# A change to a kernel

A Trainium2 kernel in Tile for eight cores. Each change is traced through the code before it is run; then its result is given, and at the end why.

## The inputs

From the reference program:

~~~python
D_MODEL = 1024
BATCH = 1
SEQ = 1024
DEPTH = 1
DEC_BATCH = 1
DEC_SEQ = 1024
PAST_LEN = 128
HEAD_DIM = 64
HEADS_PER_GROUP = 4
ATTN_PATTERNS = ((128, 1), (512, 4), (2048, 16))
N_ATTN_HEADS = HEADS_PER_GROUP * len(ATTN_PATTERNS)
ATTN_WIDTH = N_ATTN_HEADS * HEAD_DIM
ATTN_OUT_WIDTH = HEADS_PER_GROUP * HEAD_DIM
ROPE_DIM = HEAD_DIM // 4
ROPE_THETA = 500000.0
POOL_WINDOWS = (2, 4, 8, 16)
POOL_WIDTH = D_MODEL // 2
POOL_GROUP = POOL_WIDTH // len(POOL_WINDOWS)
IN_WIDTH = POOL_WIDTH + 3 * ATTN_WIDTH
D_FF = -(-8 * D_MODEL // (3 * 256)) * 256
BLOCK_Q = 64
NORM_EPS = 1e-6
kernel_name = "gated_pool_dilated_attn_encoder"
_drawn_inputs = setup_float32
def setup_float32(seed: int = 0) -> dict:
    key = jax.random.key(0)
    ks = jax.random.split(key, 18)
    f32 = jnp.float32
    def dense(k, shape, fan_in):
        return jax.random.normal(k, shape, f32) * (fan_in ** -0.5)
    def gain(k, shape):
        return 1.0 + 0.05 * jax.random.normal(k, shape, f32)
    return {
        "x_prompt": jax.random.normal(ks[0], (BATCH, SEQ, D_MODEL), f32),
        "x_sample": jax.random.normal(ks[1], (DEC_BATCH, DEC_SEQ, D_MODEL), f32),
        "norm_mix": gain(ks[2], (DEPTH, D_MODEL)),
        "w_in": dense(ks[3], (DEPTH, D_MODEL, IN_WIDTH), D_MODEL),
        "pool_maps": dense(ks[4], (DEPTH, len(POOL_WINDOWS), POOL_GROUP, POOL_GROUP), POOL_GROUP),
        "pool_scale": gain(ks[5], (DEPTH, POOL_WIDTH)),
        "w_up_pool": dense(ks[6], (DEPTH, POOL_WIDTH, D_MODEL), POOL_WIDTH),
        "w_up_attn": dense(ks[7], (DEPTH, ATTN_OUT_WIDTH, D_MODEL), ATTN_OUT_WIDTH),
        "w_gate": dense(ks[8], (DEPTH, D_MODEL, 2 * D_MODEL), D_MODEL),
        "b_gate": 0.02 * jax.random.normal(ks[9], (DEPTH, 2 * D_MODEL), f32),
        "w_out": dense(ks[10], (DEPTH, D_MODEL, D_MODEL), D_MODEL),
        "norm_ffn": gain(ks[11], (DEPTH, D_MODEL)),
        "w_ffn_gate": dense(ks[12], (DEPTH, D_MODEL, D_FF), D_MODEL),
        "w_ffn_up": dense(ks[13], (DEPTH, D_MODEL, D_FF), D_MODEL),
        "w_ffn_down": dense(ks[14], (DEPTH, D_FF, D_MODEL), D_FF),
        "norm_final": gain(ks[15], (D_MODEL,)),
    }
def setup_float32(seed=0):
    import zlib
    import numpy as np
    out = dict(_drawn_inputs(seed))
    spreads = {}
    factors = {'b_gate': 8.0}
    for name, (base, spread) in spreads.items():
        noise = np.random.default_rng([zlib.crc32(name.encode()), seed]).standard_normal(out[name].shape)
        drawn = base * np.exp(spread * noise) if base else spread * noise
        out[name] = __import__('jax').numpy.asarray(drawn.astype(out[name].dtype))
    for name, factor in factors.items():
        out[name] = (out[name] * factor).astype(out[name].dtype)
    return out
def setup_inputs():
    return {k: jnp.asarray(v).astype(jnp.bfloat16) for k, v in setup_float32(0).items()}
~~~

## The kernel

This version passes the check below.

~~~python
import numpy as np
import ml_dtypes
import concourse.bass as bass
from concourse import mybir
from concourse.kernels.custom_comms.mesh import tile_mesh_alltoall_device
from concourse.libnrt import PhysicalAddress, get_dma_mask_from_physical, logical_to_physical_core_id
BF = mybir.dt.bfloat16
F32 = mybir.dt.float32
ACT = mybir.ActivationFunctionType
ALU = mybir.AluOpType
GROUPS = [list(range(8))]
EPS = 1e-6
NEG = -1e30
def input_shard_spec():
    return {}
def _tables():
    half = 8
    inv = (500000.0 ** (-np.arange(half, dtype=np.float32) / half)).astype(np.float32)
    ang = np.arange(1024, dtype=np.float32)[:, None] * inv[None, :]
    cos, sin = np.cos(ang).T, np.sin(ang).T
    c = np.ones((128, 1024), np.float32)
    s = np.zeros((128, 1024), np.float32)
    rot = np.zeros((128, 128), np.float32)
    for b in (0, 64):
        c[b : b + 8] = cos
        c[b + 8 : b + 16] = cos
        s[b : b + 8] = sin
        s[b + 8 : b + 16] = sin
        for e in range(8):
            rot[b + e + 8, b + e] = -1.0
            rot[b + e, b + e + 8] = 1.0
    q = np.arange(128)[:, None]
    k = np.arange(256)[None, :]
    mid = np.where((k >= q) & (k <= q + 128), 0.0, NEG)
    first = np.where(np.abs(k - q) <= 64, 0.0, NEG)
    last = np.where(np.abs(k - 128 - q) <= 64, 0.0, NEG)
    k2 = np.arange(128)[None, :]
    m2 = np.where((q % 2) == (k2 % 2), 0.0, NEG)
    ident = np.eye(128)
    pos = np.arange(1024)
    icnt = np.zeros((4, 1024), np.float32)
    for i, w in enumerate((2, 4, 8, 16)):
        lo = np.clip(pos - w // 2, 0, 1024)
        hi = np.clip(pos + w // 2, 0, 1024)
        icnt[i] = 1.0 / (hi - lo).astype(np.float32)
    bf = ml_dtypes.bfloat16
    return (
        ident.astype(bf),
        np.concatenate([rot, mid, first, last, m2], axis=1).astype(bf),
        np.concatenate([c, s], axis=1)[[*range(16), *range(64, 80)]].astype(bf),
        icnt,
    )
def kernel(tc, ins, outs):
    nc = tc.nc
    E = mybir.EngineType
    pid = nc.partition_id(engines=[E.SP, E.DVE])
    with tc.manual_schedule(engines={E.PE, E.SP, E.Activation, E.DVE, E.Pool}):
        _body(tc, nc, pid, ins, outs)
def _body(tc, nc, pid, ins, outs):
    hh = pid & 3
    seq = pid >> 2
    idn_np, pack_np, cs_np, icnt_np = _tables()
    idn_d = nc.inline_tensor(idn_np)
    pack_d = nc.inline_tensor(pack_np)
    cs_d = nc.inline_tensor(cs_np)
    icnt_d = nc.inline_tensor(icnt_np)
    w_in = ins["w_in"][0]
    xs_d = (ins["x_prompt"][0], ins["x_sample"][0])
    with (
        tc.sbuf_pool(name="const", bufs=1) as cp,
        tc.sbuf_pool(name="act", bufs=1) as ap,
        tc.sbuf_pool(name="work", bufs=2) as wp,
        tc.sbuf_pool(name="wring", bufs=1) as rp,
        tc.tile_pool(name="dram", bufs=1, space=bass.MemoryType.DRAM) as dp,
        tc.psum_pool(name="ps", bufs=1) as pp,
    ):
        def bank(tag, dt=F32, shape=(128, 512)):
            return pp.tile(list(shape), dt, name="ps" + tag, tag=tag, bufs=2)
        def wtile(nm):
            return rp.tile([128, 4096], BF, name=nm, tag="wring", bufs=7)
        e_ctx = tc.sbuf_pool(name="early", bufs=1)
        ep = e_ctx.__enter__()
        warm = cp.tile([128, 1], F32, name="warm")
        nc.vector.memset(warm[:], 0.0)
        wz = cp.tile([128, 256], BF, name="wz")
        nc.vector.memset(wz[:], 0.0)
        x_seq = [ep.tile([128, 2, 1024], BF, name=f"x_seq{i}", tag=f"X{i}") for i in range(4)]
        vrow = [cp.tile([n, 128], BF, name=f"vrow{n}") for n in (128, 24)]
        nc.vector.memset(vrow[0][:], 0.0)
        idn = cp.tile([128, 128], BF, name="idn")
        nc.scalar.dma_start(idn[:], idn_d[:, :])
        nc.scalar.dma_start(vrow[0][0:8, :], ins["norm_mix"][0].rearrange("(m p) -> m p", p=128))
        ident = idn[:, 0:128]
        nc.scalar.activation(warm[:], warm[:], ACT.Exp)
        def load_x(*tiles):
            def go(x):
                for i in tiles:
                    nc.sync.dma_start(x_seq[i // 2][:, i % 2, :], x[128 * i : 128 * i + 128, :])
            with tc.If(seq < 1) as arm:
                go(xs_d[0])
            with arm.Else():
                go(xs_d[1])
        load_x(0, 1)
        wqkv = ep.tile([128, 8, 9, 64], BF, name="wqkv", tag="W")
        wq_src = w_in[:, 512:2816].rearrange(
            "(kt p) (t g hd e) -> p kt t g (hd e)", p=128, t=3, g=3, hd=4
        )
        col = hh * 64
        def wq_load(eng, sl, t, g):
            eng.dma_start(wqkv[:, :, sl, :], wq_src[:, :, t, g, bass.ds(col, 64)])
        for g in range(2):
            wq_load(nc.sync, 6 + g, 2, g)
        nc.gpsimd.dma_start(vrow[1][0:8, :], ins["norm_ffn"][0].rearrange("(m p) -> m p", p=128))
        nc.gpsimd.dma_start(vrow[1][8:24, :], ins["b_gate"][0].rearrange("(m p) -> m p", p=128))
        load_x(2)
        wq_load(nc.sync, 8, 2, 2)
        load_x(*range(3, 8))
        wq_load(nc.sync, 2, 0, 2)
        wq_load(nc.sync, 3, 1, 2)
        pack = cp.tile([128, 1024], BF, name="pack")
        nc.sync.dma_start(pack[:], pack_d[:, :])
        rotm = pack[:, 0:128]
        m_mid, m_first, m_last = (pack[:, 128 + 256 * i : 384 + 256 * i] for i in range(3))
        m2 = pack[:, 896:1024]
        cs = ep.tile([128, 2048], BF, name="cs")
        nc.gpsimd.memset(cs[:, 0:1024], 1.0)
        nc.gpsimd.memset(cs[:, 1024:2048], 0.0)
        for k in range(2):
            nc.sync.dma_start(cs[64 * k : 64 * k + 16, :], cs_d[16 * k : 16 * k + 16, :])
        wq_load(nc.sync, 0, 0, 0)
        wq_load(nc.sync, 1, 0, 1)
        wq_load(nc.sync, 4, 1, 0)
        wq_load(nc.sync, 5, 1, 1)
        xo = ap.tile([128, 2, 1024], BF, name="xo")
        for a in range(2):
            nc.sync.dma_start(xo[:, a, :], xs_d[a][bass.ds(pid * 128, 128), :])
        wpool = ep.tile([128, 8, 128], BF, name="wpool")
        nc.sync.dma_start(
            wpool[:],
            w_in.rearrange("(kt p) c -> p kt c", p=128)[:, :, bass.ds(hh * 128, 128)],
        )
        icnt = ep.tile([128, 1024], F32, name="icnt")
        nc.sync.dma_start(icnt[:], icnt_d[bass.ds(hh, 1), :].partition_broadcast(128))
        pmap = ep.tile([128, 128], BF, name="pmap")
        nc.sync.dma_start(
            pmap[:],
            ins["pool_maps"][0].rearrange("g c d -> (g c) d")[bass.ds(hh * 128, 128), :],
        )
        pscale = cp.tile([128, 1], BF, name="pscale")
        nc.sync.dma_start(
            pscale[:], ins["pool_scale"].rearrange("o (c u) -> (o c) u", u=1)[bass.ds(hh * 128, 128), :]
        )
        wg_src = ins["w_gate"][0].rearrange("(kt p) c -> p kt c", p=128)
        wg, wo = [], []
        def load_wg(i):
            t = wtile("wg")
            nc.sync.dma_start(
                t[:].rearrange("p (kt c) -> p kt c", kt=8), wg_src[:, :, 512 * i : 512 * i + 512]
            )
            wg.append(t)
        wo_src = ins["w_out"][0].rearrange("(kt p) c -> p kt c", p=128)
        def load_wo(i):
            t = wtile("wo")
            nc.sync.dma_start(
                t[:].rearrange("p (kt c) -> p kt c", kt=8), wo_src[:, :, 512 * i : 512 * i + 512]
            )
            wo.append(t)
        wua = ap.tile([128, 2, 1024], BF, name="wua")
        gfin = cp.tile([128, 1024], BF, name="gfin")
        load_wg(0)
        load_wg(1)
        neghalf = cp.tile([128, 1], F32, name="neghalf")
        nc.gpsimd.memset(neghalf[:], -0.5)
        def rstd(ss_ap, out=None):
            v = wp.tile([128, 1], F32, name="rv", tag="rv", bufs=4)
            r = wp.tile([128, 1], F32, name="rr", tag="rr", bufs=4)[:] if out is None else out
            nc.gpsimd.tensor_scalar(v[:], ss_ap, 1.0 / 1024, EPS, op0=ALU.mult, op1=ALU.add)
            nc.gpsimd.tensor_tensor(r, v[:], neghalf[:], op=ALU.pow)
            return r
        def sumsq(x_ap, dst):
            junk = wp.tile([128, 1024], BF, name="junk", tag="junk", bufs=1)
            nc.scalar.activation(junk[:, 0 : x_ap.shape[1]], x_ap, ACT.Square, accum_out=dst)
        def scaled(x_ap, r):
            d = wp.tile([128, 1024], BF, name="xn", tag="xn", bufs=1)
            nc.vector.tensor_scalar(d[:], x_ap, r, None, op0=ALU.mult)
            return d
        def scaled_T(d, gx, dst, mid=None, tags="AA"):
            for q in range(2):
                if q and mid:
                    mid()
                ps = bank(tags[q], BF, (128, 4, 128))
                for kt in range(4):
                    c0 = 128 * (4 * q + kt)
                    nc.tensor.transpose(ps[:, kt, :], d[:, c0 : c0 + 128], ident)
                nc.vector.tensor_tensor(
                    dst[:, 4 * q : 4 * q + 4, :], ps[:], gx[:, 4 * q : 4 * q + 4, :], op=ALU.mult
                )
        hT = ep.tile([128, 8, 1024], BF, name="hT")
        hO = ap.tile([128, 8, 256], BF, name="hO")
        vtok = ep.tile([128, 8, 3, 64], BF, name="vtok")
        vd = dp.tile([1024, 3, 64], BF, name="vd")
        ss_all = cp.tile([128, 12], F32, name="ss_all")
        gfT = cp.tile([128, 8], BF, name="gfT")
        bgh_t = cp.tile([128, 16], F32, name="bgh")
        bgh = bgh_t[:]
        q01 = ep.tile([128, 1024], BF, name="q01")
        k0, k1, k2 = (ep.tile([128, 1024], BF, name=f"k{g}") for g in range(3))
        q2 = ep.tile([128, 1024], BF, name="q2")
        rn = cp.tile([128, 8], F32, name="rn")
        rb = cp.tile([128, 8], BF, name="rb")
        rrow = ep.tile([128, 1024], BF, name="rrow")
        def norm_start(i, eng=nc.scalar):
            ss = ss_all[:, i : i + 1]
            if i >= 8:
                sumsq(xo[:, i - 8, :], ss)
                return xo[:, i - 8, :], rstd(ss)
            src = x_seq[i // 2][:, i % 2, :]
            if eng is nc.scalar:
                sumsq(src, ss)
            else:
                junk = wp.tile([128, 1024], BF, name="junk0", tag="xn", bufs=1)
                nc.vector.tensor_tensor_reduce(
                    junk[:], src, src, scale=1.0, scalar=0.0, op0=ALU.mult, op1=ALU.add, accum_out=ss
                )
            rstd(ss, rn[:, i : i + 1])
        def x_T(i):
            scaled_T(x_seq[i // 2][:, i % 2, :], gmx, hT[:, :, i * 128 : i * 128 + 128], None, "AC")
        def rstd_row(hf):
            ps = bank("MB"[hf])
            for j in range(4):
                nc.tensor.matmul(
                    ps[:, 128 * j : 128 * j + 128], lhsT=rb[:, 4 * hf + j : 4 * hf + j + 1].to_broadcast([128, 128]),
                    rhs=ident, start=True, stop=True,
                )
            nc.scalar.copy(rrow[:, 512 * hf : 512 * hf + 512], ps[:])
        def rstd_bf(hf):
            nc.gpsimd.tensor_copy(rb[:, 4 * hf : 4 * hf + 4], rn[:, 4 * hf : 4 * hf + 4])
        def scale_tables(hf):
            sl = slice(512 * hf, 512 * hf + 512)
            for c0 in (0, 1024):
                t = cs[:, c0 + 512 * hf : c0 + 512 * hf + 512]
                nc.vector.tensor_tensor(t, t, rrow[:, sl], op=ALU.mult)
        def v_mm(pv, i, c0, c1):
            for kt in range(8):
                nc.tensor.matmul(
                    pv[:, c0:c1], lhsT=hT[:, kt, i * 128 : i * 128 + 128],
                    rhs=wqkv[:, kt, 6:9, :].rearrange("p g e -> p (g e)")[:, c0:c1],
                    start=kt == 0, stop=kt == 7,
                )
        def v_out(pv, i):
            nc.scalar.activation(
                vtok[:, i], pv[:, 0:192].rearrange("p (g e) -> p g e", g=3), ACT.Copy, scale=rn[:, i : i + 1]
            )
        def vproj(i, tag="B"):
            pv = bank(tag)
            v_mm(pv, i, 0, 192)
            v_out(pv, i)
        rope_pending = []
        def qk_mm(hf, c):
            s0 = (0, 4, 2)[c]
            sl = slice(512 * hf, 512 * hf + 512)
            ps = bank("M")
            for kt in range(8):
                nc.tensor.matmul(
                    ps[:], lhsT=wqkv[:, kt, s0 : s0 + 2, :].rearrange("p a e -> p (a e)"), rhs=hT[:, kt, sl],
                    start=kt == 0, stop=kt == 7,
                )
            qb = ep.tile([128, 512], BF, name="qb", tag="qb", bufs=2)
            nc.scalar.copy(qb[:], ps[:])
            rope_pending.append((hf, c, qb))
        def rope():
            hf, c, qb = rope_pending.pop(0)
            sl = slice(512 * hf, 512 * hf + 512)
            pr = bank("C")
            nc.tensor.matmul(pr[:], lhsT=rotm, rhs=qb[:], start=True, stop=True)
            t1 = ep.tile([128, 512], BF, name="t1", tag="t1", bufs=2)
            t2 = ep.tile([128, 512], BF, name="t2", tag="t2", bufs=2)
            nc.vector.tensor_tensor(t1[:], qb[:], cs[:, sl], op=ALU.mult)
            nc.vector.tensor_tensor(t2[:], pr[:], cs[:, 1024 + 512 * hf : 1536 + 512 * hf], op=ALU.mult)
            q = (q01, None, q2)[c]
            if q:
                nc.vector.tensor_tensor(q[:, sl], t1[:], t2[:], op=ALU.add)
            if c == 1:
                nc.vector.tensor_tensor(k0[0:64, sl], t1[0:64], t2[0:64], op=ALU.add)
                nc.vector.tensor_tensor(k1[64:128, sl], t1[64:128], t2[64:128], op=ALU.add)
            if c == 2:
                nc.vector.tensor_tensor(k2[0:64, sl], t1[64:128], t2[64:128], op=ALU.add)
        vflat = vd[:].rearrange("n g e -> n (g e)")
        def vstore(hf):
            nc.sync.dma_start(
                vflat[512 * hf : 512 * hf + 512, :].rearrange("(t p) c -> p t c", p=128),
                vtok[:, 4 * hf : 4 * hf + 4].rearrange("p t g e -> p t (g e)"),
            )
        ones = ep.tile([128, 512], BF, name="ones")
        wps = bank("M")
        def spin(n):
            for _ in range(n):
                nc.tensor.matmul(wps[:, 0:256], lhsT=wz[:, 0:128], rhs=wz[:], start=True, stop=True)
        spin(10)
        gmx = ep.tile([128, 8, 128], BF, name="gmx")
        for q in range(2):
            ps = bank("C", F32, (128, 4, 128))
            nc.tensor.matmul(
                ps[:], lhsT=vrow[0][:], rhs=ident[:, 4 * q : 4 * q + 4].unsqueeze(2).to_broadcast([128, 4, 128]),
                start=True, stop=True,
            )
            if q:
                nc.scalar.copy(gmx[:, 4:8], ps[:])
            else:
                nc.vector.tensor_copy(gmx[:, 0:4], ps[:])
        def zero(k, rows):
            nc.gpsimd.memset(k[rows, :], 0.0)
        zero(k2, slice(64, 128))
        norm_start(0)
        norm_start(1)
        zero(k0, slice(64, 128))
        zero(k1, slice(0, 64))
        spin(3)
        x_T(0)
        spin(1)
        x_T(1)
        spin(3)
        pvs = [bank("B") for _ in range(2)]
        for g in range(2):
            for i in range(2):
                v_mm(pvs[i], i, 64 * g, 64 * g + 64)
        norm_start(2)
        x_T(2)
        for i in range(2):
            v_mm(pvs[i], i, 128, 192)
        for i in range(2):
            v_out(pvs[i], i)
        norm_start(3)
        rstd_bf(0)
        vproj(2, "M")
        x_T(3)
        norm_start(4)
        x_T(4)
        vproj(3)
        x_T(5)
        norm_start(5, nc.vector)
        vstore(0)
        norm_start(6)
        vproj(4)
        x_T(6)
        vproj(5)
        norm_start(7)
        rstd_bf(1)
        nc.gpsimd.memset(ones[:], 1.0)
        qk_mm(0, 2)
        rstd_row(0)
        scale_tables(0)
        x_T(7)
        vproj(6)
        rope()
        qk_mm(0, 0)
        vproj(7)
        st = [norm_start(8)]
        rope()
        qk_mm(0, 1)
        gps = bank("A", BF, (128, 1024))
        nc.tensor.transpose(gps[:, 0:24], vrow[1][:], ident[0:24, 0:24])
        nc.vector.tensor_copy(gfT[:], gps[:, 0:8])
        nc.vector.tensor_scalar(bgh, gps[:, 8:24], 0.5, None, op0=ALU.mult)
        rstd_row(1)
        scale_tables(1)
        st.append(norm_start(9))
        vstore(1)
        load_wg(2)
        v0 = ep.tile([128, 7, 64], BF, name="v0")
        nc.gpsimd.tensor_copy(v0[0:64], vtok[64:128, 0:7, 0, :])
        nc.gpsimd.tensor_copy(v0[64:128], vtok[0:64, 1:8, 0, :])
        v2 = ep.tile([128, 8, 64], BF, name="v2")
        nc.sync.dma_start(v2[:], vd[:, 2, :].rearrange("(i c) e -> i c e", c=8))
        v1 = ep.tile([128, 4, 2, 64], BF, name="v1")
        for b in range(2):
            nc.sync.dma_start(
                v1[:, :, b, :], vd[512 * b : 512 * b + 512, 1, :].rearrange("(p r) e -> p r e", r=4)
            )
        load_wg(3)
        wup = wtile("wup")
        nc.sync.dma_start(
            wup[:].rearrange("p (kt c) -> p kt c", kt=4),
            ins["w_up_pool"][0].rearrange("(kt p) c -> p kt c", p=128),
        )
        nc.sync.dma_start(wua[:], ins["w_up_attn"][0].rearrange("(kt p) c -> p kt c", p=128))
        load_wo(0)
        load_wo(1)
        xn = scaled(*st[0])
        qk_mm(1, 2)
        rope()
        st.pop(0)
        scaled_T(xn, gmx, hO[:, :, 0:128])
        xn = scaled(*st[0])
        qk_mm(1, 0)
        rope()
        st.pop(0)
        scaled_T(xn, gmx, hO[:, :, 128:256])
        qk_mm(1, 1)
        rope()
        u = ep.tile([128, 1024], F32, name="u", tag="X1")
        cum = ep.tile([128, 1048], F32, name="cum", tag="X0")
        nc.vector.memset(cum[:, 0:9], 0.0)
        pscale_f = cp.tile([128, 1], F32, name="pscale_f")
        nc.vector.tensor_copy(pscale_f[:], pscale[:])
        def pool_mm(hf):
            ps = bank("M")
            for kt in range(8):
                nc.tensor.matmul(
                    ps[:], lhsT=wpool[:, kt, :], rhs=hT[:, kt, 512 * hf : 512 * hf + 512],
                    start=kt == 0, stop=kt == 7,
                )
            sl = slice(512 * hf, 512 * hf + 512)
            nc.vector.tensor_tensor(u[:, sl], ps[:], rrow[:, sl], op=ALU.mult)
        def pool_scan(hf):
            nc.vector.tensor_tensor_scan(
                cum[:, 9 + 512 * hf : 521 + 512 * hf], ones[:], u[:, 512 * hf : 512 * hf + 512],
                initial=0.0 if hf == 0 else cum[:, 520:521], op0=ALU.mult, op1=ALU.add,
            )
        w2 = nc.s_assert_within(
            ((hh & 1) + 1) * (((hh >> 1) * 3) + 1), 1, 8,
            skip_runtime_bounds_check_because="a power of two picked by two bits of the core index",
        )
        w2c = nc.s_assert_within(8 - w2, 0, 7, skip_runtime_bounds_check_because="w2 is 1 to 8")
        df = ep.tile([128, 1024], F32, name="df", tag="X2")
        pooled = ep.tile([128, 1024], BF, name="pooled")
        def pool_tail():
            nc.vector.tensor_copy(cum[:, 1033:1041], cum[:, 1032:1033].to_broadcast([128, 8]))
        def pool_diff(hf):
            sl = slice(512 * hf, 512 * hf + 512)
            nc.vector.tensor_tensor(
                df[:, sl], cum[:, bass.ds(w2 + (8 + 512 * hf), 512)], cum[:, bass.ds(w2c + 512 * hf, 512)],
                op=ALU.subtract,
            )
        def pool_mean(hf):
            sl = slice(512 * hf, 512 * hf + 512)
            nc.gpsimd.tensor_tensor(df[:, sl], df[:, sl], icnt[:, sl], op=ALU.mult)
        def pool_sub(hf):
            sl = slice(512 * hf, 512 * hf + 512)
            nc.gpsimd.tensor_tensor(pooled[:, sl], df[:, sl], u[:, sl], op=ALU.subtract)
        mixp = ep.tile([128, 8, 128], BF, name="mixp")
        def pool_map(hf):
            ps = bank("C")
            nc.tensor.matmul(ps[:], lhsT=pmap[:], rhs=pooled[:, 512 * hf : 512 * hf + 512], start=True, stop=True)
            nc.scalar.activation(
                mixp[:, 4 * hf : 4 * hf + 4, :].rearrange("p t c -> p (t c)"), ps[:], ACT.Copy, scale=pscale_f[:]
            )
        th = ap.tile([128, 16, 256], BF, name="th")
        ga = ap.tile([128, 8, 256], BF, name="ga")
        pmx = ap.tile([128, 8, 128], BF, name="pmx")
        def gate_half(m, hf, tag="M"):
            wv = wg[m // 4][:].rearrange("p (kt c) -> p kt c", kt=8)
            if hf == 0:
                gate_ps[0] = bank(tag)
            ps = gate_ps[0]
            for kt in range(4 * hf, 4 * hf + 4):
                nc.tensor.matmul(
                    ps[:, 0:256], lhsT=wv[:, kt, 128 * (m % 4) : 128 * (m % 4) + 128], rhs=hO[:, kt, :],
                    start=kt == 0, stop=kt == 7,
                )
            if hf:
                nc.scalar.activation(th[:, m, :], ps[:, 0:256], ACT.Tanh, bias=bgh[:, m : m + 1], scale=0.5)
        gate_ps = [None]
        def gate(m, tag="M"):
            gate_half(m, 0, tag)
            gate_half(m, 1, tag)
        def a_up(m, tag="M"):
            wupv = wup[:].rearrange("p (kt c) -> p kt c", kt=4)
            pmv = pmx[:].rearrange("p (a g) t -> p g a t", a=2)
            ps = bank(tag)
            for kt in range(4):
                nc.tensor.matmul(
                    ps[:, 0:256], lhsT=wupv[:, kt, 128 * m : 128 * m + 128], rhs=pmv[:, kt],
                    start=kt == 0, stop=kt == 3,
                )
            nc.scalar.copy(ga[:, m, :], ps[:, 0:256])
        def plus_one(m0, m1):
            nc.gpsimd.tensor_scalar(th[:, m0:m1, :], th[:, m0:m1, :], 1.0, None, op0=ALU.add)
        def ga_mul(m0, m1):
            nc.vector.scalar_tensor_tensor(
                ga[:, m0:m1, :], th[:, m0:m1, :], 1.0, ga[:, m0:m1, :], op0=ALU.add, op1=ALU.mult
            )
        prt = ep.tile([128, 3, 8, 66], F32, name="prt")
        og = [prt[:, 0], *(ep.tile([128, 8, 66], F32, name=f"og{g}")[:] for g in (1, 2))]
        jobs = []
        q2v = q2[:].rearrange("e (i c) -> e c i", c=8)
        k2v = k2[:].rearrange("e (i c) -> e c i", c=8)
        for c in range(8):
            jobs.append((2, c, q2v[:, c], k2v[:, c], m2, [v2[:, c, :]]))
        q1v = q01[:].rearrange("e (j r) -> e r j", r=4)
        k1v = k1[:].rearrange("e (j r) -> e r j", r=4)
        for b in range(2):
            for r in range(4):
                jobs.append(
                    (1, b * 4 + r, q1v[:, r, 128 * b : 128 * b + 128], k1v[:, r, :], (m_first, m_last)[b],
                     [v1[:, r, 0, :], v1[:, r, 1, :]])
                )
        for i in range(8):
            q_ap = q01[:, 128 * i : 128 * i + 128]
            if i == 0:
                jobs.append((0, i, q_ap, k0[:, 0:256], m_first, [vtok[:, 0, 0, :], vtok[:, 1, 0, :]]))
            elif i == 7:
                jobs.append((0, i, q_ap, k0[:, 768:1024], m_last, [vtok[:, 6, 0, :], vtok[:, 7, 0, :]]))
            else:
                jobs.append(
                    (0, i, q_ap, k0[:, 128 * i - 64 : 128 * i + 192], m_mid, [v0[:, i - 1, :], v0[:, i, :]])
                )
        sps, pes, pTs = {}, {}, {}
        po_now = [None]
        def at_S(p):
            n = jobs[2 * p][4].shape[1]
            ps = bank("B", F32, (128, 2, 256))
            for i in range(2):
                _, _, q_ap, k_ap, _, _ = jobs[2 * p + i]
                nc.tensor.matmul(ps[:, i, 0:n], lhsT=q_ap, rhs=k_ap, start=True, stop=True)
            sps[p] = ps
        def at_P(p):
            n = jobs[2 * p][4].shape[1]
            ps = sps.pop(p)
            sm = ep.tile([128, 2, 256], F32, name="sm", tag="sm", bufs=3)
            pe = ep.tile([128, 2, 256], BF, name="pe", tag="pe", bufs=4)
            for i in range(2):
                g, t, _, _, mask, _ = jobs[2 * p + i]
                nm = og[g][:, t, 65:66]
                nc.vector.tensor_tensor_reduce(
                    sm[:, i, 0:n], ps[:, i, 0:n], mask, scale=-0.125, scalar=1e38,
                    op0=ALU.add, op1=ALU.min, accum_out=nm,
                )
                nc.scalar.activation(
                    pe[:, i, 0:n], sm[:, i, 0:n], ACT.Exp, bias=nm, scale=-1.0, accum_out=og[g][:, t, 64:65]
                )
            pes[p] = pe
        def at_T(p):
            n = len(jobs[2 * p][5])
            pe = pes.pop(p)
            tp = bank("A", BF, (128, 4, 128))
            for i in range(2):
                for c in range(n):
                    nc.tensor.transpose(tp[:, i * n + c, :], pe[:, i, 128 * c : 128 * c + 128], ident)
            pT = ep.tile([128, 4, 128], BF, name="pT", tag="pT", bufs=2)
            nc.vector.tensor_copy(pT[:, 0 : 2 * n, :], tp[:, 0 : 2 * n, :])
            pTs[p] = pT
        def at_AV(p):
            pT = pTs.pop(p)
            if p % 2 == 0:
                po_now[0] = bank("C", F32, (128, 4, 64))
            po = po_now[0]
            for i in range(2):
                g, t, _, _, _, vs = jobs[2 * p + i]
                n = len(vs)
                for c, v in enumerate(vs):
                    nc.tensor.matmul(
                        po[:, t % 4, :], lhsT=pT[:, i * n + c, :], rhs=v, start=c == 0, stop=c == n - 1
                    )
            if p % 2:
                nc.scalar.copy(og[g][:, t - 3 : t + 1, 0:64], po[:])
        scr = [None, dp.tile([1024, 66], F32, name="scr1"), dp.tile([1024, 66], F32, name="scr2")]
        def tok_out(g, b=0):
            if g == 2:
                nc.sync.dma_start(scr[2][:].rearrange("(i c) e -> i c e", c=8), og[2])
            else:
                half = scr[1][512 * b : 512 * b + 512, :]
                nc.sync.dma_start(half.rearrange("(p r) e -> p r e", r=4), og[1][:, 4 * b : 4 * b + 4, :])
        def tok_in(g, b=0):
            if g == 2:
                nc.sync.dma_start(prt[:, 1], scr[2][:].rearrange("(t p) e -> p t e", p=128))
            else:
                half = scr[1][512 * b : 512 * b + 512, :]
                nc.sync.dma_start(prt[:, 2, 4 * b : 4 * b + 4, :], half.rearrange("(t p) e -> p t e", p=128))
        mrg = ep.tile([128, 8, 64], BF, name="mrg")
        V = nc.vector
        cw = cp.tile([128, 3, 8], F32, name="cw")
        cd = cp.tile([128, 3, 8], F32, name="cd")
        cm = cp.tile([128, 2, 8], F32, name="cm")
        big = [ep.tile([128, 3, 4, 64], BF, name=f"big{k}") for k in range(2)]
        def weights():
            V.tensor_reduce(
                cm[:, 0], prt[:, :, :, 65].rearrange("p s t -> p t s"), axis=mybir.AxisListType.X, op=ALU.min
            )
            V.tensor_tensor(
                cw[:], cm[:, 0].unsqueeze(1).to_broadcast([128, 3, 8]), prt[:, :, :, 65], op=ALU.subtract
            )
            nc.scalar.activation(cw[:], cw[:], ACT.Exp)
        def den():
            V.tensor_tensor(cd[:], cw[:], prt[:, :, :, 64], op=ALU.mult)
            V.tensor_reduce(cm[:, 1], cd[:].rearrange("p s t -> p t s"), axis=mybir.AxisListType.X, op=ALU.add)
            V.reciprocal(cm[:, 1], cm[:, 1])
            V.tensor_tensor(cw[:], cw[:], cm[:, 1].unsqueeze(1).to_broadcast([128, 3, 8]), op=ALU.mult)
        def weigh(k):
            sl = slice(4 * k, 4 * k + 4)
            V.tensor_tensor(
                big[k][:], prt[:, :, sl, 0:64], cw[:, :, sl].unsqueeze(3).to_broadcast([128, 3, 4, 64]), op=ALU.mult
            )
        def total(k, j):
            dst = mrg[:, 4 * k : 4 * k + 4] if j == 2 else big[k][:, 0]
            V.tensor_tensor(dst, big[k][:, 0], big[k][:, j], op=ALU.add)
        fg_src = ins["w_ffn_gate"][0].rearrange("(kt p) c -> p kt c", p=128)
        fu_src = ins["w_ffn_up"][0].rearrange("(kt p) c -> p kt c", p=128)
        fgu = []
        def load_fgu(j):
            t = wtile("fgu")
            tv = t[:].rearrange("p (u kt c) -> p u kt c", u=2, kt=8)
            first = nc.sync.dma_start(tv[:, 0], fg_src[:, :, 256 * j : 256 * j + 256])
            nc.sync.dma_start(tv[:, 1], fu_src[:, :, 256 * j : 256 * j + 256])
            fgu.append(tv)
            return first
        def a2a_pool():
            tile_mesh_alltoall_device(tc, pmx[:], mixp[:], replica_groups=GROUPS)
        NQ = len(jobs) // 4
        side = {
            1: [lambda: pool_scan(0)],
            2: [lambda: tok_out(2), lambda: pool_scan(1), pool_tail],
            3: [
                lambda: pool_diff(0), lambda: pool_mean(0), lambda: pool_sub(0), lambda: pool_diff(1), lambda: pool_mean(1), lambda: pool_sub(1),
                lambda: tok_out(1, 0), lambda: tok_in(2),
            ],
            4: [lambda: tok_out(1, 1), lambda: tok_in(1, 0), lambda: tok_in(1, 1)],
            6: [
                a2a_pool,
                weights, den, lambda: weigh(0), lambda: weigh(1), lambda: total(0, 1), lambda: total(1, 1),
                lambda: total(0, 2), lambda: total(1, 2), lambda: plus_one(8, 11),
            ],
        }
        def halves(*ms):
            return [lambda m=m, hf=hf: gate_half(m, hf) for m in ms for hf in range(2)]
        fill = [
            [lambda: pool_mm(0), rope, *halves(0)], [lambda: pool_mm(1), *halves(1)], halves(2, 3), halves(4, 5), halves(6, 7),
            [*halves(8), lambda: pool_map(0), *halves(9)], [lambda: pool_map(1), *halves(10)],
        ]
        cut = ((4, 4), (2, 3), (2, 3), (2, 3), (2, 3), (2, 3), (2, 2))
        gates = list(range(11, 16))
        for q in range(NQ + 1):
            if q < NQ:
                at_S(2 * q)
                at_S(2 * q + 1)
            for i in range(2):
                if q < NQ:
                    at_P(2 * q + i)
                if q > 0:
                    at_T(2 * q - 2 + i)
            todo = fill[q]
            n0, n1 = cut[q]
            for i, part in enumerate((todo[:n0], todo[n0:n1], todo[n1:])):
                for fn in part:
                    fn()
                if q > 0 and i < 2:
                    at_AV(2 * q - 2 + i)
            for fn in side.get(q, ()):
                fn()
        mrv = ap.tile([128, 8, 64], BF, name="mrv")
        tile_mesh_alltoall_device(tc, mrv[:], mrg[:], replica_groups=GROUPS)
        e_ctx.__exit__(None, None, None)
        l_ctx = tc.sbuf_pool(name="late", bufs=1, reuse_waits="tile")
        lp = l_ctx.__enter__()
        fd_src = ins["w_ffn_down"][0].rearrange("(ft p) c -> p ft c", p=128)
        fd = []
        def gates_up_to(n):
            while len(gates) > n:
                m = gates.pop(0)
                gate(m, "MC"[len(gates) % 2])
                plus_one(m, m + 1)
        gates_up_to(2)
        for m in range(8):
            a_up(m, "CM"[m % 2])
            if m % 4 == 3:
                ga_mul(m - 3, m + 1)
        gates_up_to(1)
        last = gates.pop(0)
        gate_half(last, 0, "B")
        mT = [ap.tile([128, 256], BF, name=f"mT{kt}") for kt in range(2)]
        tps = [bank("A", BF, (128, 2, 128)) for _ in range(2)]
        for kt in range(2):
            for a in range(2):
                nc.tensor.transpose(
                    tps[kt][:, a, :],
                    mrv[:, 4 * a + 2 * kt : 4 * a + 2 * kt + 2, :].rearrange("p s e -> p (s e)"),
                    ident,
                )
        nc.vector.tensor_copy(mT[0][:].rearrange("p (a t) -> p a t", a=2), tps[0][:])
        mT_copy = nc.scalar.copy(mT[1][:].rearrange("p (a t) -> p a t", a=2), tps[1][:])
        gate_half(last, 1)
        plus_one(last, last + 1)
        for j in range(11):
            first = load_fgu(j)
            if j == 0:
                tc.add_manual_dep(
                    first.ins, mT_copy.ins.name,
                    mybir.DependencyInfo(mybir.DependencyClass.Sync, mybir.DependencyReason.DATA),
                    reason="the exchange goes first on the DMA engines",
                )
        for j in range(6):
            n = 4 if j < 5 else 2
            t = lp.tile([128, n, 1024], BF, name=f"fd{j}")
            nc.sync.dma_start(t[:], fd_src[:, 4 * j : 4 * j + n, :])
            fd.append(t)
        nc.sync.dma_start(gfin[:], ins["norm_final"][:].unsqueeze(0).partition_broadcast(128))
        mixT = lp.tile([128, 8, 256], BF, name="mixT")
        for m in range(0, 8, 2):
            ps = bank("MC"[m // 2 % 2], F32, (128, 2, 256))
            for i in range(2):
                for kt in range(2):
                    nc.tensor.matmul(
                        ps[:, i, :], lhsT=wua[:, kt, 128 * (m + i) : 128 * (m + i) + 128], rhs=mT[kt][:],
                        start=kt == 0, stop=kt == 1,
                    )
            gb = wp.tile([128, 2, 256], BF, name="gb", tag="gb", bufs=3)
            if m == 0:
                nc.vector.tensor_tensor(gb[:], ps[:], th[:, 8:10, :], op=ALU.mult)
            else:
                nc.scalar.copy(gb[:], ps[:])
                nc.vector.tensor_tensor(gb[:], gb[:], th[:, 8 + m : 10 + m, :], op=ALU.mult)
            nc.vector.tensor_tensor(mixT[:, m : m + 2, :], gb[:], ga[:, m : m + 2, :], op=ALU.add)
        x2b = lp.tile([128, 2, 1024], BF, name="x2b")
        h2T = lp.tile([128, 8, 256], BF, name="h2T")
        sf = cp.tile([128, 2, 3], F32, name="sf")
        dg = []
        gfx = lp.tile([128, 8, 128], BF, name="gfx")
        nc.gpsimd.tensor_copy(gfx[:], gfT[:].unsqueeze(2).to_broadcast([128, 8, 128]))
        def w_out(a, hf, kts, ps):
            wv = wo[hf][:].rearrange("p (kt c) -> p kt c", kt=8)
            for kt in kts:
                nc.tensor.matmul(
                    ps[:], lhsT=mixT[:, kt, 128 * a : 128 * a + 128], rhs=wv[:, kt, :],
                    start=kt == 0, stop=kt == 7,
                )
        def resid(a, hf, ps):
            sl = slice(512 * hf, 512 * hf + 512)
            nc.vector.scalar_tensor_tensor(
                x2b[:, a, sl], ps[:], 0.5, xo[:, a, sl], op0=ALU.mult, op1=ALU.add
            )
            sumsq(x2b[:, a, sl], sf[:, a, hf : hf + 1])
        def norm2(a):
            nc.gpsimd.tensor_tensor(sf[:, a, 2:3], sf[:, a, 0:1], sf[:, a, 1:2], op=ALU.add)
            dg.append(scaled(x2b[:, a, :], rstd(sf[:, a, 2:3])))
        ps2 = [bank(tag) for tag in "MC"]
        for kts in (range(2), range(2, 4)):
            for hf in range(2):
                w_out(0, hf, kts, ps2[hf])
        for hf in range(2):
            w_out(0, hf, range(4, 8), ps2[hf])
            resid(0, hf, ps2[hf])
        norm2(0)
        ps = bank("M")
        w_out(1, 0, range(8), ps)
        resid(1, 0, ps)
        ps = bank("C")
        w_out(1, 1, range(4), ps)
        scaled_T(dg[0], gfx, h2T[:, :, 0:128])
        w_out(1, 1, range(4, 8), ps)
        resid(1, 1, ps)
        norm2(1)
        actT = lp.tile([128, 22, 256], BF, name="actT")
        def ffn_block(f, t0, t1):
            n = t1 - t0
            tv = fgu[f // 2]
            cl = slice(128 * (f % 2), 128 * (f % 2) + 128)
            pg = bank("MC"[f % 2])
            for w in range(2):
                for kt in range(8):
                    nc.tensor.matmul(
                        pg[:, 256 * w : 256 * w + n], lhsT=tv[:, w, kt, cl], rhs=h2T[:, kt, t0:t1],
                        start=kt == 0, stop=kt == 7,
                    )
            sg = wp.tile([128, 256], BF, name="sg", tag="sg", bufs=3)
            nc.scalar.activation(sg[:, 0:n], pg[:, 0:n], ACT.Silu)
            nc.vector.tensor_tensor(actT[:, f, t0:t1], pg[:, 256 : 256 + n], sg[:, 0:n], op=ALU.mult)
        for f in range(4):
            if f == 3:
                scaled_T(dg[1], gfx, h2T[:, :, 128:256])
            ffn_block(f, 0, 128)
        for f in range(4):
            ffn_block(f, 128, 256)
        for f in range(4, 22):
            ffn_block(f, 0, 256)
        evs = [wtile("every")[:].rearrange("p (r f) -> p r f", r=8) for _ in range(4)]
        for ev in evs:
            nc.gpsimd.memset(ev[:, 1:8, :], 0.0)
        nc.scalar.activation(warm[:], warm[:], ACT.Sqrt)
        rall = cp.tile([128, 2, 8], F32, name="rall")
        nc.vector.memset(rall[:], 0.0)
        def to_first(cc, pieces, waits=()):
            for arm in tc.SwitchCoreId([mybir.EngineType.Pool], n=256):
                lg, node = arm.logical, arm.node_id_4
                rank = lg % 8
                phys = [logical_to_physical_core_id(lg - rank + r, node, trn_type="TRN2") for r in range(8)]
                masks = [get_dma_mask_from_physical(phys[r], phys[0]) for r in range(8)]
                to = PhysicalAddress.from_phys(phys[0], node_id=node)
                if rank:
                    for sem, slots in pieces:
                        cc.remote_dma(
                            slots(rank), slots(0), remote_sem=sem, pid=to.pnc, routing_id=to.rid,
                            dma_engine_mask=masks[rank],
                        )
                else:
                    if not waits:
                        cc.wait_entry_barrier(synchronizes=[])
                    each = sum(bin(m).count("1") for m in masks[1:])
                    for sem, n, acquire in waits:
                        cc.wait_inc(sem, n * each, acquire=acquire)
        ALL = slice(0, 128)
        def store(a, hf, r0, r1, P=ALL):
            nc.sync.dma_start(
                outs[a][0].rearrange("(r p) f -> p r f", p=128)[P, r0:r1, 512 * hf : 512 * hf + 512],
                evs[2 * a + hf][P, r0:r1, :], cond=pid < 1, bounds_check="skip_entire_dma",
            )
        def pieces_of(a, P, c0, c1):
            hf, d0 = c0 // 512, c0 % 512
            return lambda k: evs[2 * a + hf][P, k, d0 : d0 + c1 - c0]
        def piece_out(cc, a, P, sems, s3, i, c0, c1, total, last):
            junk = wp.tile([128, 1024], BF, name="junk", tag="junk", bufs=1)
            nc.scalar.activation(junk[P, 0 : c1 - c0], total, ACT.Square, accum_out=s3[P, i : i + 1])
            nc.vector.tensor_tensor(pieces_of(a, P, c0, c1)(0), total, gfin[P, c0:c1], op=ALU.mult)
            if i < last:
                prev = EPS if i == 0 else s3[P, i - 1 : i]
                nc.vector.tensor_scalar(
                    s3[P, i : i + 1], s3[P, i : i + 1], 1.0 / 1024, prev, op0=ALU.mult, op1=ALU.add
                )
                to_first(cc, [(sems[c0 // 512], pieces_of(a, P, c0, c1))])
        def finish_sends(cc, a, P, sems, s3, cuts):
            last = len(cuts) - 1
            low = sum(c1 <= 512 for _, c1 in cuts)
            sd = wp.tile([128, 1], F32, name="sd", tag="sd")
            nc.scalar.activation(
                sd[P], s3[P, last : last + 1], ACT.Sqrt, scale=1.0 / 1024, bias=s3[P, last - 1 : last]
            )
            nc.vector.reciprocal(rall[P, a, 0:1], sd[P])
            y = lp.tile([128, 1024], BF, name="y", tag="y", bufs=2)
            for hf in range(2):
                nc.vector.tensor_scalar(
                    y[P, 512 * hf : 512 * hf + 512], evs[2 * a + hf][P, 0, :], rall[P, a, 0:1], None, op0=ALU.mult
                )
            nc.sync.dma_start(
                outs[a][0][P, :], y[P, :], cond=pid < 1, bounds_check="skip_entire_dma"
            )
            to_first(
                cc,
                [(sems[2], lambda k: rall[P, a, k : k + 1]), (sems[1], pieces_of(a, P, *cuts[last]))],
                [(sems[0], low, [evs[2 * a][P]]), (sems[2], 1, [rall[P, a]]),
                 (sems[1], len(cuts) - low, [evs[2 * a + 1][P]])],
            )
        def finish_rows(a, P):
            for hf, r0, r1 in ((0, 1, 2), (0, 2, 4), (0, 4, 6), (0, 6, 8), (1, 1, 4), (1, 4, 8)):
                for k in range(r0, r1):
                    ev = evs[2 * a + hf][P, k, :]
                    if k in ((2, 6), (2, 5))[hf]:
                        nc.scalar.activation(ev, ev, ACT.Copy, scale=rall[P, a, k : k + 1])
                    else:
                        nc.vector.tensor_scalar(ev, ev, rall[P, a, k : k + 1], None, op0=ALU.mult)
                store(a, hf, r0, r1, P)
        def down_rows(cc, a, cuts, sems):
            x3 = lp.tile([128, 1024], F32, name="x3", tag="x3", bufs=1)
            s3 = wp.tile([128, 6], F32, name="s3", tag="s3", bufs=3)
            for i, (c0, c1) in enumerate(cuts):
                ps = bank("MC"[i % 2])[:, 0 : c1 - c0]
                for f in range(22):
                    nc.tensor.matmul(
                        ps, lhsT=actT[:, f, 128 * a : 128 * a + 128], rhs=fd[f // 4][:, f % 4, c0:c1],
                        start=f == 0, stop=f == 21,
                    )
                nc.vector.tensor_tensor(x3[:, c0:c1], ps, x2b[:, a, c0:c1], op=ALU.add)
                piece_out(cc, a, ALL, sems, s3, i, c0, c1, x3[:, c0:c1], len(cuts) - 1)
            finish_sends(cc, a, ALL, sems, s3, cuts)
        oT = [[lp.tile([128, 128], BF, name=f"oT{h}{k}") for k in range(2)] for h in range(2)]
        for h in range(2):
            for k in range(2):
                nc.gpsimd.memset(oT[h][k][:], 0.0)
        class Half:
            def __init__(self, cc, h, cuts, sems):
                self.cc, self.h, self.cuts, self.sems = cc, h, cuts, sems
                self.P = slice(64 * h, 64 * h + 64)
                self.s3 = wp.tile([128, 6], F32, name="s3", tag="s3", bufs=3)
                self.last = len(cuts) - 1
            def chunk(self, c):
                t0 = 128 + 64 * self.h
                ps = bank("AB"[c % 2])
                for f in range(22):
                    nc.tensor.matmul(
                        ps[:, 0:64], lhsT=fd[f // 4][:, f % 4, 128 * c : 128 * c + 128],
                        rhs=actT[:, f, t0 : t0 + 64], start=f == 0, stop=f == 21,
                    )
                nc.scalar.copy(oT[self.h][c % 2][:, 64 * self.h : 64 * self.h + 64], ps[:, 0:64])
            def back(self, c, c0, pt):
                out = pt[:, 128 * c - c0 : 128 * c - c0 + 128]
                nc.tensor.matmul(out, lhsT=ident, rhs=x2b[:, 1, 128 * c : 128 * c + 128], start=True, stop=False)
                nc.tensor.matmul(out, lhsT=oT[self.h][c % 2][:], rhs=ident, start=False, stop=True)
            def run(self, i0, i1):
                for i in range(i0, i1):
                    c0, c1 = self.cuts[i]
                    pt = bank("MC"[i % 2])[:, 0 : c1 - c0]
                    cs_ = list(range(c0 // 128, c1 // 128))
                    for n, c in enumerate(cs_):
                        self.chunk(c)
                        if n:
                            self.back(cs_[n - 1], c0, pt)
                        elif self.pending:
                            self.pending()
                    def rest(i=i, c0=c0, c1=c1, pt=pt, c=cs_[-1]):
                        self.back(c, c0, pt)
                        piece_out(self.cc, 1, self.P, self.sems, self.s3, i, c0, c1, pt[self.P], self.last)
                    self.pending = rest
            pending = None
            def flush(self):
                self.pending()
                self.pending = None
        with tc.collective(replica_groups=GROUPS, sems=9, shared_outs=[*evs, rall[:]]) as cc:
            down_rows(cc, 0, [(0, 512), (512, 1024)], cc.sems[0:3])
            cuts = [(0, 256), (256, 512), (512, 768), (768, 896), (896, 1024)]
            h0 = Half(cc, 0, cuts, cc.sems[3:6])
            h0.run(0, 2)
            finish_rows(0, ALL)
            h0.run(2, 5)
            h0.flush()
            finish_sends(cc, 1, h0.P, h0.sems, h0.s3, cuts)
            h1 = Half(cc, 1, cuts, cc.sems[6:9])
            h1.run(0, 2)
            finish_rows(1, h0.P)
            h1.run(2, 5)
            h1.flush()
            finish_sends(cc, 1, h1.P, h1.sems, h1.s3, cuts)
            finish_rows(1, h1.P)
        l_ctx.__exit__(None, None, None)
~~~

## The check

Each version is built for the chip and then run in the instruction-level simulator with its race detector on. The run must end, and the outputs must be finite and agree with the reference within bounds. A version can fail by a data race, a semaphore race, a deadlock, NaN or inf, wrong values, a read of memory that it has not written, or a refusal by the build. The simulator fills memory that was never written with NaN and refuses most reads of bytes that still belong to an earlier tile. Tile gives a tile its slot at its first write; tiles of one tag take their slots in the order in which the code first writes them, while other ready work may be reordered; a deadlock over slots is found when the kernel is built.

## Change 1, to the kernel above

~~~diff
--- before.py
+++ after.py
@@ -838,11 +838,13 @@
                 [(sems[0], low, [evs[2 * a][P]]), (sems[2], 1, [rall[P, a]]),
                  (sems[1], len(cuts) - low, [evs[2 * a + 1][P]])],
             )
-        def finish_rows(a, P):
+        def finish_rows(a, P, hfs, act):
             for hf, r0, r1 in ((0, 1, 2), (0, 2, 4), (0, 4, 6), (0, 6, 8), (1, 1, 4), (1, 4, 8)):
+                if hf not in hfs:
+                    continue
                 for k in range(r0, r1):
                     ev = evs[2 * a + hf][P, k, :]
-                    if k in ((2, 6), (2, 5))[hf]:
+                    if act and k in ((2, 6), (2, 5))[hf]:
                         nc.scalar.activation(ev, ev, ACT.Copy, scale=rall[P, a, k : k + 1])
                     else:
                         nc.vector.tensor_scalar(ev, ev, rall[P, a, k : k + 1], None, op0=ALU.mult)
@@ -860,9 +862,9 @@
                 nc.vector.tensor_tensor(x3[:, c0:c1], ps, x2b[:, a, c0:c1], op=ALU.add)
                 piece_out(cc, a, ALL, sems, s3, i, c0, c1, x3[:, c0:c1], len(cuts) - 1)
             finish_sends(cc, a, ALL, sems, s3, cuts)
-        oT = [[lp.tile([128, 128], BF, name=f"oT{h}{k}") for k in range(2)] for h in range(2)]
+        oT = [[lp.tile([128, 128], BF, name=f"oT{h}{k}") for k in range(3)] for h in range(2)]
         for h in range(2):
-            for k in range(2):
+            for k in range(3):
                 nc.gpsimd.memset(oT[h][k][:], 0.0)
         class Half:
             def __init__(self, cc, h, cuts, sems):
@@ -870,6 +872,7 @@
                 self.P = slice(64 * h, 64 * h + 64)
                 self.s3 = wp.tile([128, 6], F32, name="s3", tag="s3", bufs=3)
                 self.last = len(cuts) - 1
+                self.queue = []
             def chunk(self, c):
                 t0 = 128 + 64 * self.h
                 ps = bank("AB"[c % 2])
@@ -878,44 +881,36 @@
                         ps[:, 0:64], lhsT=fd[f // 4][:, f % 4, 128 * c : 128 * c + 128],
                         rhs=actT[:, f, t0 : t0 + 64], start=f == 0, stop=f == 21,
                     )
-                nc.scalar.copy(oT[self.h][c % 2][:, 64 * self.h : 64 * self.h + 64], ps[:, 0:64])
-            def back(self, c, c0, pt):
-                out = pt[:, 128 * c - c0 : 128 * c - c0 + 128]
+                nc.scalar.copy(oT[self.h][c % 3][:, 64 * self.h : 64 * self.h + 64], ps[:, 0:64])
+            def back(self, c):
+                i = next(i for i, (c0, c1) in enumerate(self.cuts) if c0 <= 128 * c < c1)
+                c0, c1 = self.cuts[i]
+                if 128 * c == c0:
+                    self.pt = bank("MC"[i % 2])[:, 0 : c1 - c0]
+                out = self.pt[:, 128 * c - c0 : 128 * c - c0 + 128]
                 nc.tensor.matmul(out, lhsT=ident, rhs=x2b[:, 1, 128 * c : 128 * c + 128], start=True, stop=False)
-                nc.tensor.matmul(out, lhsT=oT[self.h][c % 2][:], rhs=ident, start=False, stop=True)
-            def run(self, i0, i1):
-                for i in range(i0, i1):
-                    c0, c1 = self.cuts[i]
-                    pt = bank("MC"[i % 2])[:, 0 : c1 - c0]
-                    cs_ = list(range(c0 // 128, c1 // 128))
-                    for n, c in enumerate(cs_):
-                        self.chunk(c)
-                        if n:
-                            self.back(cs_[n - 1], c0, pt)
-                        elif self.pending:
-                            self.pending()
-                    def rest(i=i, c0=c0, c1=c1, pt=pt, c=cs_[-1]):
-                        self.back(c, c0, pt)
-                        piece_out(self.cc, 1, self.P, self.sems, self.s3, i, c0, c1, pt[self.P], self.last)
-                    self.pending = rest
-            pending = None
-            def flush(self):
-                self.pending()
-                self.pending = None
+                nc.tensor.matmul(out, lhsT=oT[self.h][c % 3][:], rhs=ident, start=False, stop=True)
+                if 128 * c + 128 == c1:
+                    piece_out(self.cc, 1, self.P, self.sems, self.s3, i, c0, c1, self.pt[self.P], self.last)
+            def run(self, c0, c1, lag):
+                for c in range(c0, c1):
+                    self.chunk(c)
+                    self.queue.append(c)
+                    while len(self.queue) > lag:
+                        self.back(self.queue.pop(0))
         with tc.collective(replica_groups=GROUPS, sems=9, shared_outs=[*evs, rall[:]]) as cc:
             down_rows(cc, 0, [(0, 512), (512, 1024)], cc.sems[0:3])
             cuts = [(0, 256), (256, 512), (512, 768), (768, 896), (896, 1024)]
-            h0 = Half(cc, 0, cuts, cc.sems[3:6])
-            h0.run(0, 2)
-            finish_rows(0, ALL)
-            h0.run(2, 5)
-            h0.flush()
-            finish_sends(cc, 1, h0.P, h0.sems, h0.s3, cuts)
-            h1 = Half(cc, 1, cuts, cc.sems[6:9])
-            h1.run(0, 2)
-            finish_rows(1, h0.P)
-            h1.run(2, 5)
-            h1.flush()
-            finish_sends(cc, 1, h1.P, h1.sems, h1.s3, cuts)
-            finish_rows(1, h1.P)
+            before = 0, ALL
+            for h in range(2):
+                half = Half(cc, h, cuts, cc.sems[3 + 3 * h : 6 + 3 * h])
+                half.run(0, 4, 2)
+                finish_rows(*before, (0,), False)
+                half.run(4, 6, 2)
+                finish_rows(*before, (1,), False)
+                half.run(6, 8, 1)
+                half.run(8, 8, 0)
+                finish_sends(cc, 1, half.P, half.sems, half.s3, cuts)
+                before = 1, half.P
+            finish_rows(*before, (0, 1), True)
         l_ctx.__exit__(None, None, None)
~~~

### Trace

1. The diff in order.
- `finish_rows(a, P, hfs, act)` gains a filter on `hf` and a switch for the ScalarE rows. It touches `evs`, `rall` and the stores.
- `oT` grows from two to three `[128, 128]` BF tiles per half in pool `late`, and the memset loop grows with it.
- `Half.__init__` adds `self.queue`.
- `chunk` writes `oT[self.h][c % 3]`; its bank tags stay `"AB"[c % 2]`.
- `back(self, c)` finds its cut, takes the `"MC"[i % 2]` bank at the first chunk of a cut, and calls `piece_out` at the last one.
- `run(c0, c1, lag)` replaces `run`/`rest`/`flush`.
- The driver becomes a loop over two halves, with `before` carrying the rows to finish.

2. Do the `finish_rows` filters lose a row? The tuple has four entries for `hf` 0 (rows 1 to 7) and two for `hf` 1 (rows 1 to 7). The calls with `(0,)` and then `(1,)` cover all six, and the last call with `(0, 1)` covers all six. With `act` False, the rows formerly done by `nc.scalar.activation(ev, ev, ACT.Copy, ...)` go to `nc.vector.tensor_scalar` with the same `[P, 1]` fp32 scalar. VectorE can do this on BF rows in SBUF. Coverage is complete.

3. Does `finish_rows` run before its data has arrived? For h = 0, `before` is `(0, ALL)`, and `down_rows(cc, 0, ...)` has already issued its `finish_sends`, whose `wait_inc(..., acquire=...)` names `evs[0]`, `rall[:, 0]` and `evs[1]`. For h = 1, `before` is `(1, slice(0, 64))`, and half 0's `finish_sends` precedes it. Half 1's pieces land on partitions 64 to 127 of `evs[2]` and `evs[3]`, disjoint from the rows then being scaled. The acquire closes this.

4. Is `oT` overwritten before it is read? With lag 2, chunk 0 writes slot 0, chunk 1 slot 1, chunk 2 slot 2; after chunk 2 the queue is [0, 1, 2] and `back(0)` reads slot 0. Chunk 3 then writes slot 0, after that read in program order, and Tile draws the write-after-read edge. Chunk 7 writes slot 1, last used by chunk 4, whose `back` came after chunk 6. The columns outside the half are zeroed by the memset, whose loop is also `range(3)`. Three slots suffice. The growth is two tiles of 256 bytes per partition, which is small.

5. PSUM: each cut's bank is taken at its first `back`. Cuts 0 to 4 take M, C, M, C, M, with two buffers per tag. `self.pt` serves one cut until its last chunk, and cuts are met in ascending order, so no `pt` is replaced early. Chunk banks A and B are released by the ScalarE copy, which needs no later `back`. In `back`, the first matmul has `start=True` and the second `start=False, stop=True`, with no other group's start between them in that bank, as the Trainium skill's PSUM page requires for groups sharing a bank. No slot cycle appears.

6. Run the driver by hand for h = 0, asking whether every cut reaches `piece_out`.
- `run(0, 4, 2)`: chunks 0 to 3; backs 0 and 1. Back 1 ends cut 0 (128·1 + 128 = 256), so piece 0 goes out. Queue [2, 3].
- `run(4, 6, 2)`: chunk 4 then back 2; chunk 5 then back 3. Piece 1 (256 to 512) goes out. Queue [4, 5].
- `run(6, 8, 1)`: chunk 6 makes [4, 5, 6], so backs 4 and 5 run and piece 2 (512 to 768) goes out; queue [6]. Chunk 7 makes [6, 7], back 6 runs, and piece 3 (768 to 896) goes out; queue [7].
- `run(8, 8, 0)` should drain chunk 7. But the lines are:
  `for c in range(c0, c1):`
  `    self.chunk(c)`
  `    self.queue.append(c)`
  `    while len(self.queue) > lag:`
  The `while` has the indentation of `self.chunk(c)`, so it is in the body of the `for`. `range(8, 8)` is empty, so the `while` is never reached and the queue keeps [7].

7. What does the missing `back(7)` leave unwritten? `piece_out` for i = 4 never runs. It was the only writer of `s3[P, 4:5]` (by `accum_out=s3[P, i : i + 1]`) and of `evs[3][P, 0, 384:512]` (by `pieces_of(a, P, 896, 1024)(0)`). The `nc.gpsimd.memset(ev[:, 1:8, :], 0.0)` starts at row 1, so that part of row 0 has no other writer.

8. Who reads those bytes? `finish_sends(cc, 1, ...)` sets `last = 4` and executes `nc.scalar.activation(sd[P], s3[P, last : last + 1], ACT.Sqrt, ...)`, reading column 4 of an `s3` tile. The tag has `bufs=3` and three tiles are made (one in `down_rows`, one per half), so that slot has no previous owner and column 4 holds only the fill. Next, the `y` loop for `hf = 1` reads all 512 columns of `evs[3][P, 0, :]`. Columns 384 to 511 lie in a `wring` slot which earlier weights occupied and which the `every` tile has not written there. Both are reads without a writer, on every core and in every schedule. `sends` of `cuts[last]` also source these bytes.

9. Does anything fail before? `down_rows` for a = 0 is unaltered: its cuts are (0, 512) and (512, 1024), and both pieces run. Semaphore counts remain as before, because `finish_sends` itself sends the last piece; so no wait starves. The reads of step 8 occur at the end of half 0.

10. Weighing: slots, banks, the row split and the arrival waits hold. The certain fault is the empty drain call: chunk 7 of each half is never transposed back, and `finish_sends` reads `s3` column 4 and a quarter of an `evs` row that nothing wrote. The NaN fill could also show as NaN in `sd`, but the prime cause, met at the read itself, is unwritten memory. The forecast is a refused read of unwritten or stale bytes.

Verdict before the run: it reads memory that it has not written, or goes out of bounds (chance of passing: 2 in 100).

### Result

The version read memory that it had not written, or went out of bounds.

~~~text
concourse.bass_interp.WorkerFailure: Worker process crashed during simulation: 4 (exit code 1), 5 (exit code 1), 6 (exit code 1), 7 (exit code 1), 8 (exit code 1)
Worker 4 raised RuntimeError: Attempt to read data for sbuf tensor s3_2837 (id: 231) accessed memory that's uninitialized
(The other workers' errors are in this exception's `raised`, and on stderr.)
~~~

## Trying a fix

Steps 6 to 8 found this fault. The message, `s3_2837` read while uninitialized, fits the unwritten column 4 of `s3` that `finish_sends` reads. A repair must run `back(7)` after `chunk(7)`; moving the `while` out of the `for` would instead let `chunk(3)` overwrite `oT` slot 0 before `back(0)`.

~~~diff
--- before.py
+++ after.py
@@ -909,6 +909,6 @@
                 half.run(4, 6, 2)
                 finish_rows(*before, (1,), False)
-                half.run(6, 8, 1)
-                half.run(8, 8, 0)
+                half.run(6, 7, 1)
+                half.run(7, 8, 0)
                 finish_sends(cc, 1, half.P, half.sems, half.s3, cuts)
                 before = 1, half.P
~~~

`run(6, 7, 1)` does chunk 6, then backs 4 and 5. `run(7, 8, 0)` does chunk 7, then backs 6 and 7, so pieces 3 and 4 both go out before `finish_sends` and the queue ends empty. Slots of `oT`, the five cut banks and the semaphore counts stay as traced. The remaining risk is a fault after the old stopping point, in the second half or the regrouped `finish_rows` calls, but their acquires and partitions are unchanged. Chance of passing: 94 in 100.

The patched version passed the check.

The run confirms that the read is gone and that no other fault was behind it in the simulator; a chip did not run it. The patch cures the fault, adds no order and gives up nothing of the change; both halves share the two edited lines, and `run` still drains nothing on an empty range. The forecast says that pieces 3 and 4 "both go out before `finish_sends`": piece 4 is only computed there. `if i < last:` skips its send, and `finish_sends` makes it.

## Why change 1 failed

A read needs a writer that ran before it, and a loop body over an empty range writes nothing: this follows from the code and from the check's rule on unwritten memory. Before the change, `flush` called `self.pending()` outside any loop, so the last cut always reached `piece_out`. A chip would be harmed too (not run): the sum of squares and 128 output columns of the last cut would be computed from whatever those bytes held, and that sum scales all 1024 columns of each row in the half.

The trace in hindsight. The forecast was right. Step 6 decided it, by running `run(8, 8, 0)` by hand and placing the `while` inside the `for`; steps 7 and 8 followed the missing call to its readers. Step 10 named NaN in `sd` as another way for the fault to show and forecast a refused read; the message reports such a read, of `s3`. The second unwritten region that step 8 named, 128 columns of row 0 of `evs[3]`, is also written in the patched version, since `back(7)` now runs.

To carry over. When a delayed queue replaces an explicit flush, run the final drain call by hand with its real range: a drain loop nested in a `for` does nothing on an empty range, so the last item's writers vanish while their readers stay.
